# A change to a kernel

A Trainium2 kernel in Tile. Each change is traced through the code before it is run; then its result is given, and at the end why.

## The inputs

From the reference program:

~~~python
D_MODEL = 1024
BATCH = 1
SEQ = 1024
DEPTH = 1
CHUNK = 64
Q_BLOCK = 128
EPS = 1e-6
ATTN_HEADS = 16
HEAD_DIM = 64
Q_RANK = 256
KV_RANK = 128
IDX_HEADS = 16
IDX_DIM = 64
TOPK_MAX = 256
NUM_BUCKETS = 32
MAX_DISTANCE = 128
D_INNER = 2 * D_MODEL
SSD_HEADDIM = 64
SSD_HEADS = D_INNER // SSD_HEADDIM
SSD_GROUPS = 8
D_STATE = 128
CONV_W = 4
CONV_DIM = D_INNER + 2 * SSD_GROUPS * D_STATE
D_FF = -(-8 * D_MODEL // (3 * 256)) * 256
IN_SIZES = [Q_RANK, KV_RANK, IDX_DIM, IDX_HEADS, D_INNER, CONV_DIM, SSD_HEADS, D_MODEL, D_MODEL]
IN_COLS = int(sum(IN_SIZES))
IN_SPLITS = [int(v) for v in np.cumsum(IN_SIZES)[:-1]]
kernel_name = "hybrid_dsa_ssd_gated_block"
~~~

The reference program's inputs, by name, type and shape:

~~~text
x: float32 [1, 1024, 1024]
c: float32 [1, 1024]
positions: int32 [1, 1024]
ada_w: float32 [1024, 6144]
ada_b: float32 [6144]
pre_norm_mix: float32 [1024]
post_norm_mix: float32 [1024]
pre_norm_ffn: float32 [1024]
post_norm_ffn: float32 [1024]
w_in: float32 [1024, 8688]
q_norm: float32 [256]
kv_norm: float32 [128]
w_uq: float32 [256, 2048]
w_uv: float32 [16, 128, 64]
rel_bias: float32 [32, 16]
w_qidx: float32 [256, 1024]
kidx_norm: float32 [64]
conv_w: float32 [4, 4096]
conv_b: float32 [4096]
dt_bias: float32 [32]
a_log: float32 [32]
d_skip: float32 [32]
ssd_norm: float32 [2048]
w_o_attn: float32 [1024, 1024]
w_o_ssd: float32 [2048, 1024]
w_out: float32 [1024, 1024]
w_ffn_in: float32 [1024, 5632]
w_ffn_out: float32 [2816, 1024]
~~~

## The kernel

This version passes the check below. Parts that the changes do not touch are left out, as marked.

~~~python
import math
from contextlib import ExitStack, contextmanager
from itertools import zip_longest
import numpy as np
import concourse.bass as bass
import concourse.tile as tile
from concourse import mybir
F32 = mybir.dt.float32
F32R = mybir.dt.float32r
BF = mybir.dt.bfloat16
AF = mybir.ActivationFunctionType
OP = mybir.AluOpType
AX = mybir.AxisListType
P = 128
D = 1024
L = 1024
KT = D // P
NT = L // P
# ... lines 19 to 27 left out
QC = 256
# ... lines 29 to 35 left out
POA_BOTH = 5
# ... lines 37 to 39 left out
SK = 8
COLS = {}
# ... lines 42 to 53 left out
    def __call__(self, name, shape=None, dt=F32):
        return self.pool.tile(list(shape or (P, self.cols)), dt, name=name, tag=self.tag, bufs=self.slots)
def build(tc, a, dbg=None, stop=99, slots=None):
    nc = tc.nc
    V, S, G, T, SP = nc.vector, nc.scalar, nc.gpsimd, nc.tensor, nc.sync
# ... lines 59 to 61 left out
    con = ctx.enter_context(tc.tile_pool(name="con", bufs=1))
    sm = ctx.enter_context(tc.tile_pool(name="sm", bufs=2))
    wp = ctx.enter_context(tc.tile_pool(name="wp", bufs=2))
    vp = ctx.enter_context(tc.tile_pool(name="vp", bufs=1))
    H_ = Arena(ctx, tc, "H", n_slots["H"], 512)
    Q = Arena(ctx, tc, "Q", n_slots["Q"], 512)
    R = Arena(ctx, tc, "R", n_slots["R"], 1024)
    EV = Arena(ctx, tc, "EV", n_slots["EV"], 512)
# ... lines 70 to 89 left out
    def in_order(*engines, behind=False):
# ... lines 91 to 96 left out
        for i in traced[n:]:
            if i.engine in engines:
                if i.engine in prev:
                    tc.add_manual_dep(i, prev[i.engine], mybir.DependencyInfo(
# ... lines 101 to 104 left out
    def behind(ins):
        i = ins.ins
        if i.engine in barrier:
            tc.add_manual_dep(i, barrier[i.engine], mybir.DependencyInfo(
                mybir.DependencyClass.NoSync, mybir.DependencyReason.DATA), reason="behind")
        return i.name
    class Stream:
# ... lines 112 to 117 left out
        def tile(self, part, dt):
            return wp.tile([P, self.width, P], dt, name=self.tag + "raw hi lo".split()[part],
                           tag=self.tag + str(part), bufs=self.bufs[part])
        def load(self):
            src, kt = self.q[len(self.tiles)]
            raw, hi, lo = self.tile(0, F32), self.tile(1, F32R), self.tile(2, F32R)
            self.issue = behind(SP.dma_start(raw[:, :kt], src))
            self.hi = behind(S.activation(hi[:, :kt], raw[:, :kt], AF.Copy))
            self.lo = behind(self.eng[len(self.tiles) % len(self.eng)].tensor_tensor(lo[:, :kt], raw[:, :kt], f(hi[:, :kt]), op=OP.subtract))
            self.tiles.append((hi, lo))
# ... lines 128 to 134 left out
        raw, hi, lo = (wp.tile([P, 4, P], dt, name=tag, tag=tag, bufs=1)
                       for tag, dt in (("uraw", F32), ("uh", F32R), ("ul", F32R)))
        behind(SP.dma_start(raw, src))
        behind(S.activation(hi, raw, AF.Copy))
        behind(G.tensor_tensor(lo, raw, f(hi), op=OP.subtract))
# ... lines 140 to 145 left out
    def col(name, j=0, n=1):
        o, _ = COLS[name]
        return vec[:, o + j:o + j + n]
# ... lines 149 to 153 left out
    dsk = con.tile([P, 16], F32, name="dsk")
# ... lines 155 to 180 left out
        for pi, ((hi, lo), k0, ks) in enumerate(pcs):
# ... lines 182 to 187 left out
    def dense_steps(o, b, w, xs, n=6):
        i = 0
        for (hi, lo), k0, ks in w:
# ... lines 191 to 196 left out
    def wpieces(ks, n=4):
        return [(W.next(), 0, ks[i:i + n]) for i in range(0, len(ks), n)]
    def split_to(src, hi, lo, lo_eng=None):
        S.activation(hi, src, AF.Copy)
        (lo_eng or V).tensor_tensor(lo, src, f(hi), op=OP.subtract)
    def split(alloc, src, name, shape=None, lo_eng=None):
        hi = alloc(name + "h", shape, F32R)
# ... lines 204 to 226 left out
        (S if k in (1, 3, 5) else SP).dma_start(X0[k][0], a["xT"][k][:, half(0)])
# ... lines 228 to 253 left out
    def ada_slow(j):
        acc = sm.tile([P, P], F32, name="adas", bufs=4)
        ts = [wp.tile([P, 4, P], F32, name="adaw", tag="adaw", bufs=2) for h in range(2)]
        for h, t in enumerate(ts):
            tc.add_manual_dep(SP.dma_start(t, a["ada_w"][j - 16][:, 4 * h:4 * h + 4]).ins, ada_after[0], mybir.DependencyInfo(
                mybir.DependencyClass.NoSync, mybir.DependencyReason.DATA), reason="behind")
            behind(G.tensor_tensor(t, t, cs[:, 4 * h:4 * h + 4, None].to_broadcast([P, 4, P]), op=OP.mult))
# ... lines 261 to 264 left out
    rx, Hs, first = [None, None], [([None, None], [None, None]) for _ in range(KT)], {}
    def x_load(b, after):
        for k in range(KT):
            t = Q(f"x{k}")
            tc.add_manual_dep(SP.dma_start(t, a["xT"][k][:, half(b)]).ins, after, mybir.DependencyInfo(
                mybir.DependencyClass.NoSync, mybir.DependencyReason.DATA), reason="behind")
            X0[k][b] = t
    def x_squares(b, ks, sums):
        for k in ks:
# ... lines 274 to 278 left out
    def k_load(k, gate=None, after=None):
        raw = EV("p1raw", (P, 3, P))
        ts = [R(f"ada{k}", (P, 4, 256)) for _ in range(2)]
        if gate is not None:
            for t in (raw[:, 0], ts[0][:, 0], ts[1][:, 0]):
                S.activation(t[:, 0:1], gate[:, 0:1], AF.Copy)
        i = SP.dma_start(raw, a["w_p1"][k]).ins
        if after:
            tc.add_manual_dep(i, after, mybir.DependencyInfo(
                mybir.DependencyClass.NoSync, mybir.DependencyReason.DATA), reason="behind")
        for h in range(2):
            last = SP.dma_start(ts[h], a["ada_p"][k][h])
            if after:
                tc.add_manual_dep(last.ins, i.name, mybir.DependencyInfo(
                    mybir.DependencyClass.NoSync, mybir.DependencyReason.DATA), reason="behind")
# ... lines 294 to 302 left out
        V.tensor_tensor(X0[k][b], X0[k][b], rx[b], op=OP.mult)
    def k_h(k, b):
        x = X0[k][b]
        hi, lo = HB[b][k]
        i1 = S.activation(hi, x, AF.Identity, bias=mod[:, k:k + 1], scale=amul[:, k:k + 1])
        V.tensor_scalar(x, x, amul[:, k:k + 1], mod[:, k:k + 1], op0=OP.mult, op1=OP.add)
        i2 = (G if b and k > 1 else V).tensor_tensor(lo, x, f(hi), op=OP.subtract)
        if k == 7:
            barrier.update((i.ins.engine, i.ins.name) for i in (i1, i2))
# ... lines 312 to 319 left out
    def const_loads():
        behind(SP.dma_start(mask384, a["mask384"]))
        behind(SP.dma_start(dtb, a["dt_bias"][None, :].to_broadcast([P, 32])))
        behind(SP.dma_start(alb, a["a_log"][None, :].to_broadcast([P, 32])))
        for e in range(2):
            behind(SP.dma_start(dsk[64 * e:64 * e + 64],
                                a["d_skip"][e:e + 1, :].to_broadcast([64, 16])))
    SP.dma_start(ident, a["ident"])
    with in_order(*ORDERED):
        p = bank_d("warm")
        for i in range(WARM):
            T.matmul(p, ones, ones[:, None, :].to_broadcast([P, 4, P]), start=i == 0, stop=i == WARM - 1)
        sums = [None, None], [None, None]
        x_squares(0, range(2), sums[0])
        i = k_load(0, X0[1][0]).ins
        for k in (1, 2, 3):
            i = k_load(k, after=i.name).ins
# ... lines 337 to 343 left out
        S.activation(rx[0], pr0, AF.Copy)
# ... lines 345 to 379 left out
        S.activation(rx[1], pr1, AF.Copy)
# ... lines 381 to 383 left out
        i = k_load(5).ins
# ... lines 385 to 390 left out
        for k in range(5, KT):
            if k > 5:
                i = k_load(k).ins
# ... lines 394 to 413 left out
    ks8 = list(range(8))
# ... lines 415 to 417 left out
    QN = [([None, None], [None, None]) for _ in range(2)]
    KS = ([None, None], [None, None])
    lat = [[Q("lat") for b in BS] for t in range(4)]
    for t, pp in ((0, pp1[0]), (1, pp1[1]), (2, pp1[2]), (3, pmi)):
        for b in BS:
            if b:
                V.tensor_copy(lat[t][b], pp[b])
            else:
                S.activation(lat[t][b], pp[b], AF.Copy)
    misc = lat[3]
    for b in BS:
# ... lines 429 to 436 left out
        for t in range(2):
            V.scalar_tensor_tensor(raw[t], raw[t], col("q_norm", t), pr, op0=OP.mult, op1=OP.mult)
            QN[t][0][b], QN[t][1][b] = split(Q, raw[t], "qn", lo_eng=G)
            dump("qn", raw[t], (t, slice(None), half(b)))
    for b in BS:
# ... lines 442 to 445 left out
        V.scalar_tensor_tensor(kn[0:64], m[0:64], col("kidx_norm")[0:64], pr[0:64], op0=OP.mult, op1=OP.mult)
        hi, lo = Q("ksh", dt=F32R), Q("ksl", dt=F32R)
        for o in (0, 64):
            S.activation(hi[o:o + 64], kn[0:64], AF.Copy)
# ... lines 450 to 452 left out
    widx = con.tile([P, NT, 16], F32, name="widx")
    dt = con.tile([P, NT, 32], F32, name="dt")
    tmp = [R("dt_tmp", (P, 4, NT, 32)) for _ in range(2)]
    xd, e, q, pl = (tmp[0][:, i] for i in range(4))
    dA = tmp[1][:, 0]
    for b in BS:
# ... lines 459 to 463 left out
        V.tensor_tensor(xd[:, 4 * b:4 * b + 4], pt3[:, :, 64:96], dtb[:, None, :].to_broadcast([P, 4, 32]), op=OP.add)
    def dt_part():
        S.activation(e, xd, AF.Abs)
        i = S.activation(e, e, AF.Exp, scale=-1.0).ins.name
        nA = con.tile([P, 32], F32, name="nA")
        tc.add_manual_dep(S.activation(nA, alb, AF.Exp).ins, i, mybir.DependencyInfo(
            mybir.DependencyClass.NoSync, mybir.DependencyReason.DATA), reason="behind")
        V.tensor_scalar(q, e, 2.0, None, op0=OP.add)
        V.reciprocal(q, q)
        V.tensor_tensor(q, e, q, op=OP.mult)
        V.tensor_tensor(e, q, q, op=OP.mult)
# ... lines 475 to 477 left out
        V.scalar_tensor_tensor(pl, pl, 1.0, q, op0=OP.add, op1=OP.mult)
        V.tensor_scalar(pl, pl, 2.0, None, op0=OP.mult)
        V.scalar_tensor_tensor(dt, xd, 0.0, pl, op0=OP.max, op1=OP.add)
        V.scalar_tensor_tensor(dA, dt, -1.0, nA[:, None, :].to_broadcast([P, NT, 32]), op0=OP.mult, op1=OP.mult)
        pc = bank("pcum")
        pcv = pc[:, 0:256].rearrange("p (c t h) -> p c t h", c=NCH, t=2)
        dAv = dA.rearrange("p (c t) h -> p c t h", t=2)
        T.matmul(pc[:, 0:256], tri, dA.rearrange("p t h -> p (t h)"), start=True, stop=False)
        T.matmul(pcv[:, :, 1, :], ones, dAv[:, :, 0, :], start=False, stop=True)
# ... lines 487 to 493 stand in the diff
        decay = con.tile([P, NT, 32], F32, name="decay")
# ... lines 495 to 500 stand in the diff
        for b in BS:
            pa = bank("pacT")
            for t in range(4):
                T.transpose(pa[0:32, t * P:(t + 1) * P], acum[:, 4 * b + t, :], ident)
            for dst, fn in ((d_ac, AF.Copy), (d_ea, AF.Exp)):
                t = acT[b][0:32, 512 * (fn == AF.Exp):512 * (fn == AF.Exp) + 512]
                S.activation(t, pa[0:32], fn)
# ... lines 508 to 515 stand in the diff
    S.dma_start(rbias, a["rel_bias"])
    S.dma_start(rlast, a["rel_bias"][15:16, :].to_broadcast([32, 16]))
    V.tensor_tensor(rbias, rbias, rlast, op=OP.subtract)
    pb = bank("ptbl")
    T.matmul(pb[0:16, 0:384], rbias, onehot, start=True, stop=True)
    S.activation(tbl, pb[0:16, 0:384], AF.Copy)
    SP.dma_start(d_tbl, tbl)
    SP.dma_start(d_skew, d_tbl[:, None, :].to_broadcast([16, P, 384]))
    if stop <= 1:
# ... lines 525 to 527 left out
    acc = {i: (Q if i < 4 else R)(f"acc{i}") for i in range(QT0, NT)}
    for c in range(8):
# ... lines 530 to 534 left out
        for hh in range(2):
            o, oo = 64 * hh, 64 - 64 * hh
            qs = []
            for b in BS:
# ... lines 539 to 541 left out
                S.activation(t[o:o + 64, cl], pv, AF.Copy)
                V.tensor_tensor(t[oo:oo + 64, cl], pv, f(t[o:o + 64, cl]), op=OP.subtract)
                qs.append(t)
            qss.append(qs)
        for hh in range(2):
            qs = qss[hh]
            hd = 2 * c + hh
            for i in range(QT0, NT):
                n = (i + 1) * P
                st = qs[i // 4][:, (i % 4) * P:(i % 4 + 1) * P]
                rel = R("rel")
                for b in range(-(-n // 512)):
# ... lines 554 to 557 left out
                    S.activation(rel[:, 512 * b:512 * b + w_], pr[:, 0:w_], AF.Relu)
                ws = widx[:, i, hd:hd + 1]
                if hd == 0:
# ... lines 561 to 563 left out
    uvraw = [Q("uvraw") for _ in range(2)]
    for x, raw in enumerate(uvraw):
        SP.dma_start(raw.rearrange("p (a n) -> p a n", a=4), a["w_uv"][4 * x:4 * x + 4].rearrange("a p h n -> p a (h n)"))
    KVT = (R("kvth", dt=F32R), R("kvtl", dt=F32R))
    for b in BS:
# ... lines 569 to 571 left out
        V.scalar_tensor_tensor(kv, kv, col("kv_norm"), pr, op0=OP.mult, op1=OP.mult)
        split_to(kv, KVT[0][:, half(b)], KVT[1][:, half(b)], lo_eng=G)
        dump("kv", kv, (slice(None), half(b)))
    for x in range(2):
        uvp = split(Q, uvraw[x], "uv")
        for j in range(NT):
# ... lines 578 to 581 left out
            S.activation(t, pv, AF.Copy)
            SP.dma_start(d_v[4 * x:4 * x + 4, :, j, :].rearrange("a p n -> p a n"), t.rearrange("p (a n) -> p a n", a=4))
    TINY = 2.0 ** -126
    class Ranked:
        def __init__(self, tiles, eng):
            self.tiles, self.eng = tiles, eng
            self.n = [(i + 1) * P for i in tiles]
            for name in ("c", "ce", "cand", "cnt", "kk", "ks", "sg", "tm"):
                setattr(self, name, sm.tile([P, len(tiles)], F32, name=name + "_", tag=name + eng, bufs=1))
# ... lines 591 to 594 left out
        def count(self, op, at, eng):
            for x, y in self.rows():
# ... lines 597 to 600 left out
                else:
                    S.activation(jk, y, AF.Sign, scale=-1.0, bias=a_, accum_out=o)
        def take(self, eng):
# ... lines 604 to 607 left out
            else:
                E.tensor_tensor(tm, self.cnt, self.ks, op=OP.is_le)
            E.tensor_tensor(tm, tm, self.cand, op=OP.mult)
            E.tensor_tensor(self.c, self.c, tm, op=OP.max)
        def start(self):
            for (x, y), i in zip(self.rows(), self.tiles):
# ... lines 614 to 618 left out
            for x, y in self.rows():
# ... lines 620 to 622 left out
                V.tensor_scalar(self.ks[:, x:x + 1], self.kk[:, x:x + 1], -2.0, float(n), op0=OP.mult, op1=OP.add)
# ... lines 624 to 647 left out
        def mark(self):
# ... lines 649 to 652 left out
            for x, d in self.rows():
                eq, run = R("eq")[:, 0:self.n[x]], R("run")[:, 0:self.n[x]]
                V.tensor_scalar(eq, d, 0.0, None, op0=OP.is_equal)
                V.tensor_tensor_scan(run, eq, eq, 0.0, op0=OP.add, op1=OP.max)
                V.scalar_tensor_tensor(run, run, self.tm[:, x:x + 1], eq, op0=OP.is_le, op1=OP.mult)
                V.scalar_tensor_tensor(run, d, 0.0, run, op0=OP.is_gt, op1=OP.max)
                V.tensor_scalar(MK[self.tiles[x]], run, 1.0, -NEG, op0=OP.subtract, op1=OP.mult)
    mkp = con.tile([P, 4224], BF, name="mk", tag="mk")
    MK = {}
    o_ = 0
    for i in range(QT0, NT):
# ... lines 664 to 668 left out
    for _ in zip_longest(*(g.bits() for g in groups)):
# ... lines 670 to 672 left out
    if dbg is not None and "mk" in dbg:
        for i in MK:
            n = (i + 1) * P
            t = R("t")
# ... lines 677 to 682 left out
    def biases(hp, u):
# ... lines 684 to 686 left out
        for i in (2 * u, 2 * u + 1):
# ... lines 688 to 691 left out
            j = G.tensor_tensor(nm[:, :, 0:nw], att["nb"][:, :, 256 - nw:256], mk[:, None, :].to_broadcast([P, 2, nw]), op=OP.add)
            if hp == 0 and u in U_ORDER[:2]:
                tc.add_manual_dep(j.ins, W.lo, mybir.DependencyInfo(
                    mybir.DependencyClass.NoSync, mybir.DependencyReason.DATA), reason="behind")
            out.append(nm)
        return out
    def att_scores(u, uq, nms, out):
# ... lines 699 to 703 left out
        S.activation(qh, pq, AF.Copy, scale=qscale)
        V.scalar_tensor_tensor(ql, pq, qscale, f(qh), op0=OP.mult, op1=OP.subtract)
        QQ = (qh, ql)
        rr = sm.tile([P, 4], F32, name="rr", bufs=4)
        out["rr"] = rr
        yield
        for t in range(2):
# ... lines 711 to 716 left out
            for hh in range(2):
                st = [QQ[x][:, 256 * hh + 128 * t:256 * hh + 128 * t + 128] for x in range(2)]
                if u >= 2:
                    lg = R("lg")
                else:
                    if hh == 0:
                        pair = R("lg")
                    lg = pair[:, half(hh)]
                mx = sm.tile([P, 4], F32, name="mx", bufs=6)
# ... lines 726 to 733 left out
                if near > a_:
                    parts.append((a_, a_, near, MK[i][:, a_:near]))
                if a_:
                    parts.append((0, 0, a_, MK[i][:, 0:a_]))
                m = 3e38
                for x, (o_, s_, e_, add) in enumerate(parts):
                    V.tensor_tensor_reduce(lg[:, s_:e_], pb_[o_][:, s_ - o_:e_ - o_], add, op0=OP.add, op1=OP.min,
                                           scale=-1.0, scalar=m, accum_out=mx[:, x:x + 1])
# ... lines 742 to 745 left out
    def att_out(hp, u, vt, PR):
# ... lines 747 to 778 left out
        S.activation(rb, po[:, 256:512], AF.Copy)
# ... lines 780 to 782 left out
    def weave(x, nx, y, ny, z=iter(()), nz=0, lead=1):
# ... lines 784 to 794 left out
        for g in (x, y):
            for _ in g:
# ... lines 797 to 803 left out
    def attention(steps, beside, fill, nf):
        ahead = biases(*steps[0])
        for n, s_ in enumerate(steps + [None]):
            nxt = iter(())
            if s_ is not None:
                hp, u = s_
                if u == U_ORDER[0]:
                    vt = vp.tile([P, NT, P], F32, name="vt", bufs=1)
                    SP.dma_start(vt, d_v[hp])
                    att["w"] = small_weights(a["w_uq"][hp]), vt
                uq, vt = att["w"]
                PR = {}
                nms, ahead = ahead, biases(*steps[n + 1]) if n + 1 < len(steps) else None
# ... lines 817 to 822 left out
            order.append(out)
# ... lines 824 to 829 left out
            if s_ is not None:
                att["prev"] = (hp, u, vt, PR)
            beside()
    slow, late = iter(range(16, 48)), []
    def ada_next():
        next(sums, None)
        j = next(slow, None)
        if late and (j is None or len(late) > 2):
            ada_col(*late.pop(0))
        if j is not None:
            late.append(ada_slow(j))
# ... lines 841 to 845 left out
    def gate(c, dst, fn, scale=1.0):
        p = wide(c)
        for b in BS:
            t = EV("g")
            S.activation(t, p[b], fn, scale=scale)
            SP.dma_start(dst[:, half(b)], t)
    def conv(ch, dst):
        p = wide(17 + ch)
        ts = [EV("cv") for b in BS]
        for b in BS:
            S.activation(ts[b], p[b], AF.Identity, bias=col("conv_b", ch), scale=col("cw3", ch))
        for s, nm_ in ((1, "cw2"), (2, "cw1"), (3, "cw0")):
            w = col(nm_, ch)
# ... lines 859 to 868 left out
    KH = FT // 2
    d_t = dr.tile([4, 4, P, KH, P], F32, name="d_t")
    units = iter([(c, k0) for c in range(4) for k0 in (0, 4, 8)])
    sum_bufs = [wp.tile([P, 4, P], F32, name="adaw", tag="adaw", bufs=2) for _ in range(2)]
    both = vp.tile([P, NT, P], F32, name="vt", bufs=1)
    sum_bufs += [both[:, 0:4], both[:, 4:8]]
    def weight_sums(c, k0):
        n = min(4, KH - k0)
        b11, b12, b21, b22 = (x[:, 0:n] for x in sum_bufs)
        for x, t, o in ((b11, c, 0), (b12, 4 + c, 0), (b22, 4 + c, KH), (b21, c, KH)):
            tc.add_manual_dep(SP.dma_start(x, a["w_ffn_out"][t][:, o + k0:o + k0 + n]).ins, W.issue, mybir.DependencyInfo(
                mybir.DependencyClass.NoSync, mybir.DependencyReason.DATA), reason="behind")
# ... lines 881 to 886 left out
    def ssd_sums():
        for c in range(4):
            for k0 in (0, 4):
                x, y, z = (EV("wsum", (P, 4, P)) for _ in range(3))
                def load(d, t, o):
                    tc.add_manual_dep(SP.dma_start(d, a["w_o_ssd"][t][:, o + k0:o + k0 + 4]).ins, ada_after[0], mybir.DependencyInfo(
                        mybir.DependencyClass.NoSync, mybir.DependencyReason.DATA), reason="behind")
                def store(i, d):
                    SP.dma_start(d_s[i, c][:, k0:k0 + 4], d)
                load(x, c, 0)
                load(y, 4 + c, 0)
                load(z, 4 + c, SK)
# ... lines 899 to 907 left out
                load(x, c, SK)
# ... lines 909 to 918 left out
    def conv_steps(ch, dst):
# ... lines 920 to 922 left out
        def tap(t, p, b, s, nm_):
            c = col(nm_, ch)
# ... lines 925 to 927 left out
        def first(t, p, b):
            S.activation(t, p, AF.Identity, bias=col("conv_b", ch), scale=col("cw3", ch))
# ... lines 930 to 940 left out
        for b in BS:
            p, t = bank_d("pw"), EV("cv")
            for _ in dense_steps(p, b, w, Hs):
                if pend:
                    pend.pop(0)()
                yield
            pend.extend(lambda f_=f_, t=t, p=p, b=b: f_(t, p, b) for f_ in (first, others, end))
            pend.pop(0)()
            yield
    def gate_steps(c, dst):
        W.plan(col_tile(a["w_in"][c]))
        w = wpieces(ks8)
        for b in BS:
            p = bank_d("pw")
            yield from dense_steps(p, b, w, Hs)
            t = EV("g")
            S.activation(t, p, AF.Tanh, scale=0.5)
            SP.dma_start(dst[:, half(b)], t)
            yield
    def woven():
        for kind in WOVEN:
            if kind == "a":
                t = next(n_a)
                yield from gate_steps(49 + t, d_sga[t])
            else:
                tiles = group_tiles(next(n_x))
                for t in tiles:
                    yield from conv_steps(*t)
# ... lines 969 to 980 left out
    halved = col("conv_b", 0, 5 * 32)
    V.tensor_scalar(halved, halved, 0.5, None, op0=OP.mult)
    units = [(hp, u) for hp in range(8) for u in U_ORDER]
    fill = woven()
    with in_order(mybir.EngineType.PE):
        attention(units, ada_next, fill, [3] * 33)
        for _ in fill:
            pass
        while pend:
            pend.pop(0)()
    for _ in range(35):
        ada_next()
    state = con.tile([P, GROUPS, 256], F32, name="state", tag="mk")
    ysq = [Q("ysq") for b in BS]
    exps = [None]
    def ssd_in(c, g, out):
        hs = slice(4 * g, 4 * g + 4)
        cl = slice(QC * c, QC * c + QC)
        ld = R("ld", (P, 4, 256))
        bc, xs = ld[:, 0:2], ld[:, 2:4]
        SP.dma_start(bc, d_bc[g].rearrange("j p l -> p j l")[:, :, cl])
        SP.dma_start(xs, d_xs[2 * g:2 * g + 2].rearrange("j p l -> p j l")[:, :, cl])
        out["bc"], out["xs"] = bc, xs
        BT, CT = bc[:, 0], bc[:, 1]
        al = R("al", (P, 4, QC))
# ... lines 1006 to 1016 stand in the diff
        T.matmul(pcb[:, 256:384], BT[:, 128:256], CT[:, 128:256], start=True, stop=True)
# ... lines 1018 to 1024 stand in the diff
        for t in range(2):
            for j in range(2):
                T.transpose(px[:, 256 * t + 128 * j:256 * t + 128 * j + 128], xs[:, j, P * t:P * t + P], ident)
        X = Q("X", (P, 2, 4, 64))
        V.tensor_tensor(X, px.rearrange("p (t h n) -> p t h n", t=2, h=4),
                        dt[:, 2 * c:2 * c + 2, hs, None].to_broadcast([P, 2, 4, 64]), op=OP.mult)
        out["X"] = X
        yield
        if c < NCH - 1:
            pbn = bank("pbn")
            for t in range(2):
                T.transpose(pbn[:, P * t:P * t + P], BT[:, P * t:P * t + P], ident)
            bn = Q("bn", (P, 2, P))
            S.activation(bn.rearrange("p t n -> p (t n)"), pbn[:, 0:256], AF.Copy)
            Xd = Q("Xd", (P, 2, 4, 64))
            G.tensor_tensor(Xd, X, decay[:, 2 * c:2 * c + 2, hs, None].to_broadcast([P, 2, 4, 64]), op=OP.mult)
            out["bn"], out["Xd"] = bn, Xd
        yield
    def ssd_out(c, g, z):
        hs = slice(4 * g, 4 * g + 4)
        cl = slice(QC * c, QC * c + QC)
        X, M, xs, CT = z["X"], z["M"], z["xs"], z["bc"][:, 1]
        st = state[:, g]
        zy = (vp.tile([P, NT, P], F32, name="vt", bufs=1).rearrange("p (j x) n -> p j (x n)", j=4) if (4 * g + c) % 3 == 0
              else R("zy", (P, 4, 256)))
        zc, yt = zy[:, 0:2], zy[:, 2:4]
        SP.dma_start(zc, d_z[2 * g:2 * g + 2].rearrange("j p l -> p j l")[:, :, cl])
        if c:
            for e in range(2):
                SP.dma_start(yt[64 * e:64 * e + 64],
                             d_ea[c, hs].rearrange("(j e) l -> e j l", e=2)[e:e + 1].to_broadcast([64, 2, QC]))
        pyd = bank("pyd")
        for j in range(2):
            for e in range(2):
                o = pyd[64 * e:64 * e + 64, 256 * j:256 * j + 256]
                T.matmul(o, X[:, 0, 2 * j + e], M[j][:, e], start=True, stop=False, skip_group_check=True)
                T.matmul(o[:, 128:256], X[:, 1, 2 * j + e], M[2][:, 2 * j + e], start=False, stop=True, skip_group_check=True)
        if c < NCH - 1:
            pst = bank("pst")
            for t in range(2):
                T.matmul(pst[:, 0:256], z["bn"][:, t], z["Xd"][:, t].rearrange("p h n -> p (h n)"), start=t == 0, stop=t == 1)
        yield
        if c:
            pyo = bank("pyo")
            for j in range(2):
# ... lines 1070 to 1081 stand in the diff
        sq = Q("ysqt", (P, 2, 256))
        tc.add_manual_dep(S.activation(sq, yt, AF.Square).ins, exps[0][1], mybir.DependencyInfo(
            mybir.DependencyClass.NoSync, mybir.DependencyReason.DATA), reason="behind")
        for j in range(2):
            ya_ = ysq[c // 2][:, QC * (c % 2):QC * (c % 2) + QC]
            if g == 0 and j == 0:
                S.activation(ya_, sq[:, j], AF.Copy)
            else:
                V.tensor_tensor(ya_, ya_, sq[:, j], op=OP.add)
        if c == 0:
            S.activation(st, pst[:, 0:256], AF.Copy)
        elif c < NCH - 1:
            G.tensor_tensor(st.rearrange("p (h n) -> p h n", h=4), st.rearrange("p (h n) -> p h n", h=4),
                            cdec[:, c, hs, None].to_broadcast([P, 4, 64]), op=OP.mult)
            V.tensor_tensor(st, st, pst[:, 0:256], op=OP.add)
        yield
    YO = [[None] * SK for _ in range(8)]
    def y_raw(k, b):
        t = EV("yl")
        SP.dma_start(t, d_y[k][:, half(b)])
        return t
    def y_parts(i, j, src, where, scale=None, eng=V):
        hi, lo = where("yh", dt=F32R), where("yw", dt=F32R)
        if scale is None:
            ins = S.activation(hi, src, AF.Copy)
            eng.tensor_tensor(lo, src, f(hi), op=OP.subtract)
        else:
            ins = S.activation(hi, src, AF.Copy, scale=scale)
            V.scalar_tensor_tensor(lo, src, scale, f(hi), op0=OP.mult, op1=OP.subtract)
        YO[i][j] = hi, lo
        return ins.ins
    def y_load(ks, places):
        for k in ks:
            y_parts(1 + k // SK, k % SK, y_raw(k, 0), places(k), col("ssd_norm", k))
    def beside():
        AT = [([None, None], [None, None]) for _ in range(KT)]
        def at_load(b, ks, where):
            raws = [EV("atl") for k in ks]
            for t, k in zip(raws, ks):
                SP.dma_start(t, d_att[k][:, half(b)])
            return b, ks, where, raws
        def at_split(b, ks, where, raws):
            for t, k in zip(raws, ks):
                hi, lo = where("ath", dt=F32R), where("atl", dt=F32R)
                i = S.activation(hi, t, AF.Copy).ins
                for j in (ahead[0], *exps[0]):
                    tc.add_manual_dep(i, j, mybir.DependencyInfo(
                        mybir.DependencyClass.NoSync, mybir.DependencyReason.DATA), reason="behind")
                (G if k % 2 else V).tensor_tensor(lo, t, f(hi), op=OP.subtract)
                AT[k][0][b], AT[k][1][b] = hi, lo
        ahead = [None]
        def anchor(ins):
            ahead[0] = ins.ins.name
        def gate_run(t, b, w):
            p = bank_d("pw")
            yield from dense_steps(p, b, w, Hs)
            g = EV("g")
            anchor(S.activation(g, p, AF.Tanh, scale=0.5))
            SP.dma_start(d_gb[t][:, half(b)], g)
            yield
        def poa_run(t, b, w):
            ya = EV("ya")
            SP.dma_start(ya, d_sga[t][:, half(b)])
            p = bank_d("poa")
            yield from dense_steps(p, b, w, AT)
            i = V.scalar_tensor_tensor(ya, ya, 1.0, p, op0=OP.add, op1=OP.mult)
            SP.dma_start(d_ya[t][:, half(b)], ya)
            yield
        def two_tiles(src, ts):
            W.plan(col_tile(src[ts[0]]) + col_tile(src[ts[1]])[:1])
            return [wpieces(ks8), [(W.next(), 0, ks8[:4]), (small_weights(src[ts[1]][:, 4:8]), 0, ks8[4:])]]
        for t in range(6):
            yield from gate_steps(57 + t, d_gb[t])
        ld = at_load(0, range(AT_IN_Q), Q)
        w = two_tiles([a["w_in"][57 + t] for t in range(8)], (6, 7))
        yield from gate_run(6, 0, w[0])
        at_split(*ld)
        ld = at_load(0, range(AT_IN_Q, KT), H_)
        yield from gate_run(7, 0, w[1])
        at_split(*ld)
        ld = at_load(1, range(4), H_)
        yield from gate_run(6, 1, w[0])
        at_split(*ld)
        ld = at_load(1, range(4, KT), H_)
        yield from gate_run(7, 1, w[1])
        w = two_tiles(a["w_o_attn"], (0, 1))
        yield from poa_run(0, 0, w[0])
        at_split(*ld)
        yield from poa_run(1, 0, w[1])
        for i in range(2):
            yield from poa_run(i, 1, w[i])
        for ts, bs in [((t,), BS) for t in range(2, POA_BOTH)] + [(range(POA_BOTH, 8), (b,)) for b in BS]:
            for t in ts:
                W.plan(col_tile(a["w_o_attn"][t]))
                w = wpieces(ks8)
                for b in bs:
                    yield from poa_run(t, b, w)
            if bs == (0,):
                y_load(range(12), y_place)
    def y_place(k):
        return Q if k in Y_IN_Q else H_
    filler = beside() if stop != 3 else iter(())
    with in_order(mybir.EngineType.PE):
        prev = None
        for n, s_ in enumerate([(c, g) for g in range(GROUPS) for c in range(NCH)] + [None]):
            z = {}
            steps = ([ssd_in(*s_, z)] * 4 if s_ else []) + ([ssd_out(*prev)] * 3 if prev else [])
            k, nf = 0, 4 - n % 2
            for _ in range(0 if s_ else 4):
                next(filler, None)
# ... lines 1192 to 1197 left out
        for _ in filler:
# ... lines 1199 to 1207 left out
    gm = con.tile([P, 8], F32, name="gm")
    V.tensor_tensor(gm, mod[:, 16:24], col("post_mix", 0, 8), op=OP.mult)
    am2 = con.tile([P, 8], F32, name="am2")
    V.scalar_tensor_tensor(am2, mod[:, 32:40], 1.0, col("pre_ffn", 0, 8), op0=OP.add, op1=OP.mult)
    dm2 = con.tile([P, 4], F32, name="dm2")
    V.tensor_tensor(dm2, mod[:, 28:32], mod[:, 24:28], op=OP.subtract)
    gf = con.tile([P, 8], F32, name="gf")
    V.tensor_tensor(gf, mod[:, 40:48], col("post_ffn", 0, 8), op=OP.mult)
    after = {}
    def behind_merge(ins):
        i = ins.ins
        tc.add_manual_dep(i, after[i.engine], mybir.DependencyInfo(
            mybir.DependencyClass.NoSync, mybir.DependencyReason.DATA), reason="behind")
    def merge_in(t, b):
        sb, ld = EV("sgb"), EV("yal")
        for x, src in ((sb, d_gb), (ld, d_ya)):
            SP.dma_start(x, src[t][:, half(b)])
        return sb, ld
    def merge_gate(b, sb):
        V.scalar_tensor_tensor(sb, sb, 1.0, rys[b], op0=OP.add, op1=OP.mult)
    def merge_out(t, b, src, sb, ld, where=None):
        V.tensor_tensor(sb, src, sb, op=OP.mult)
        V.tensor_tensor(sb, sb, ld, op=OP.add)
        hi, lo = (where("mg", dt=F32R), where("mg", dt=F32R)) if where else in_r("mg")
        i1 = S.activation(hi, sb, AF.Copy).ins
        i2 = V.tensor_tensor(lo, sb, f(hi), op=OP.subtract).ins
        MG[b][t] = ([hi] * 2, [lo] * 2)
        after[i1.engine], after[i2.engine] = i1.name, i2.name
    def dense_some(o, w, xs, ks, first, last):
        for n, k in enumerate(ks):
            hi, lo = w[k // 4][0]
            for i, (wt, xi) in enumerate(((hi, 0), (hi, 1), (lo, 0))):
                T.matmul(o, wt[:, k % 4, :], xs[k][xi][0], start=first and n == 0 and i == 0,
                         stop=last and n == len(ks) - 1 and i == 2)
    def mixed(b, MG, out):
        mix, sacc, two = [], None, []
        for t in range(8):
            if b == 1 and t < 2:
                if t == 0:
                    for order in ((4, 5, 6, 7, 0, 1, 2), (0, 1, 2, 4, 5, 6, 7)):
                        p, w = bank_d("pot"), wpieces(ks8)
                        dense_some(p, w, MG, order, True, False)
                        two.append((p, w))
# ... lines 1251 to 1258 left out
            S.activation(mx_, p, AF.Copy, scale=0.5)
            S.activation(sq, p, AF.Square, scale=0.5)
# ... lines 1261 to 1263 left out
            mix.append(mx_)
# ... lines 1265 to 1267 left out
    def residual_steps(b, mix, sacc, x1, n=8):
# ... lines 1269 to 1271 left out
        sacc, xs = None, []
        def x_load(t):
            xs.append(Q("xr"))
            SP.dma_start(xs[t], a["xT"][t][:, half(b)])
        for t in range(min(8, n + 2)):
            x_load(t)
        for t in range(8):
            xr = xs[t]
# ... lines 1280 to 1282 left out
            if b == 0:
                behind_merge(j)
                tc.add_manual_dep(j.ins, W.lo, mybir.DependencyInfo(
                    mybir.DependencyClass.NoSync, mybir.DependencyReason.DATA), reason="behind")
# ... lines 1287 to 1292 left out
            x1.append(xr)
# ... lines 1294 to 1302 left out
    def modulated(src, t, hi, lo):
        m = mod[:, 24 + t:25 + t]
        i = S.activation(hi, src, AF.Identity, bias=m)
        return i, V.scalar_tensor_tensor(lo, src, m, f(hi), op0=OP.add, op1=OP.subtract)
# ... lines 1307 to 1329 left out
    def in_r(name):
        t = R(name, (P, 2, 512), F32R)
        return t[:, 0], t[:, 1]
    ws_ = a["w_o_ssd"]
    SRC = {1: [ws_[c][:, 0:SK] for c in range(4)], 2: [ws_[c][:, SK:16] for c in range(4)],
           3: [ws_[4 + c][:, SK:16] for c in range(4)], 4: d_s[3], 5: d_s[0], 6: d_s[1], 7: d_s[2]}
# ... lines 1336 to 1344 left out
    mk4 = con.tile([P, 4, 512], F32, name="mk4", tag="mk")
    vts = vp.tile([P, NT, P], F32, name="vt", bufs=1).rearrange("p (i k) n -> p i (k n)", i=2)
    p1s = [vts[:, 0], vts[:, 1]] + [wp.tile([P, 4, P], F32, name="p1s", tag="adaw", bufs=2).rearrange("p k m -> p (k m)")
                                    for _ in range(2)]
    u2s, u4s, banks, gates = [mk4[:, i] for i in range(4)], [], {}, {}
    def both_sums(k):
        def work(x):
            y21, y22 = x[:2]
            S.activation(y21, y21, AF.Copy, scale=col("ssd_norm", k))
            V.scalar_tensor_tensor(y21, y22, col("ssd_norm", SK + k), y21, op0=OP.mult, op1=OP.add)
            if k % 2 == 0:
                S2.append(R("s2", (P, 2, 512)))
# ... lines 1357 to 1361 left out
            else:
                V.scalar_tensor_tensor(s2, x[2], col("ssd_norm", k), y21, op0=OP.mult, op1=OP.subtract)
            y_parts(6, k, s2, Q)
            y_parts(5, k, y21, H_)
        return lambda: [y_raw(k, 1), y_raw(SK + k, 1)] + [y_raw(k, 0)] * (k > 3), work
    def last_sum(k):
        def work(x):
            s2 = S2[k // 2][:, k % 2]
            V.scalar_tensor_tensor(s2, x[0], col("ssd_norm", SK + k), s2, op0=OP.mult, op1=OP.add)
            y_parts(3, k, s2, H_)
        return lambda: (y_raw(SK + k, 0),), work
    def third_sum(k, where):
        def work(x):
            V.tensor_tensor(x[0], x[0], x[1], op=OP.subtract)
            y_parts(7, k, x[0], where, col("ssd_norm", k))
        return lambda: (y_raw(k, 0), y_raw(k, 1)), work
    def plain(i, k, b):
        return lambda: (y_raw(SK + k, b),), lambda x: y_parts(i, k, x[0], H_, col("ssd_norm", SK + k))
# ... lines 1380 to 1399 left out
    def ahead_of(x):
        if x in tasks and x not in loaded:
            loaded[x] = [load() for load, _ in tasks[x]]
    def ssd_step(x, nxt):
        i, c = x
        ahead_of(x)
        for (_, work), got in zip(tasks[x], loaded[x]):
# ... lines 1407 to 1454 left out
        for t, _ in enumerate(mixed(0, MG[0], out)):
# ... lines 1456 to 1462 left out
        for t, _ in enumerate(mixed(1, MG[1], out)):
# ... lines 1464 to 1467 left out
    def w_tile(part, name):
        return wp.tile([P, 4, P], F32, name=name, tag="w" + str(part), bufs=(n_slots["raw"], n_slots["hi"], n_slots["lo"])[part])
# ... lines 1470 to 1492 left out
    held, lower_n, sum_n, ahead = {}, [0], [0], [None]
    def sum_tile(name):
        tag, bufs = SUMS[sum_n[0] % 5]
        sum_n[0] += 1
        return wp.tile([P, 4, P], F32, name=name, tag=tag, bufs=bufs)
    def lower(t):
        ws = []
        for nm, h in (("a21", 0), ("a22", 1)):
            tag, bufs = LOWER[lower_n[0] % 5]
# ... lines 1502 to 1506 left out
    LOWER = [("w1", n_slots["hi"])] * 3 + [("adaw", 2)] * 2
    SUMS = [("w2", n_slots["lo"])] * 3 + [("uh", 1), ("ul", 1)]
# ... lines 1509 to 1513 left out
                both = vp.tile([P, NT, P], F32, name="vt", bufs=1)
# ... lines 1515 to 1535 left out
    def gate_up(t):
# ... lines 1537 to 1552 left out
        if t == 0:
            tc.add_manual_dep(i, ahead[0], mybir.DependencyInfo(
                mybir.DependencyClass.NoSync, mybir.DependencyReason.DATA), reason="behind")
        V.tensor_tensor(s2, s1, a11, op=OP.subtract)
# ... lines 1557 to 1569 left out
        V.tensor_tensor(a21, a11, a21, op=OP.subtract)
        product(p, w_parts(a21), "3", False)
        V.tensor_tensor(u1, p, u1, op=OP.add)
        V.tensor_tensor(a12, a12, s2, op=OP.subtract)
        product(p5, w_parts(a12), "22", False)
        V.tensor_tensor(g1, p5, g1, op=OP.add)
        S.activation(g1, g1, AF.Silu)
        V.tensor_tensor(g1, g1, u1, op=OP.mult)
        SP.dma_start(d_a[t][:, half(1)], g1)
        product(p, w_parts(a22), "4", False)
        ahead[0] = parts_last[0]
# ... lines 1581 to 1586 left out
    with in_order(mybir.EngineType.PE, behind=True):
# ... lines 1588 to 1595 left out
        for _ in fill:
# ... lines 1597 to 1600 left out
    vts = vp.tile([P, NT, P], F32, name="vt", bufs=1).rearrange("p (i k) n -> p i (k n)", i=2)
# ... lines 1602 to 1616 left out
    xs = [[] for _ in range(7)]
# ... lines 1618 to 1620 left out
    def held_to(ins):
        i = ins.ins
        if i.engine in last:
            tc.add_manual_dep(i, last[i.engine], mybir.DependencyInfo(
# ... lines 1625 to 1630 left out
    def parts(i, src, anchored=False):
        hi, lo = pair()
        xs[i].append((hi, lo))
        ins = S.activation(hi, src, AF.Copy)
        if anchored:
            held_to(ins)
        V.tensor_tensor(lo, src, f(hi), op=OP.subtract)
# ... lines 1638 to 1640 left out
        held_to(V.tensor_tensor(S2[k], x21, x22, op=OP.add))
        V.tensor_tensor(S2[k], S2[k], x11, op=OP.subtract)
# ... lines 1643 to 1669 left out
    ks = range(KH)
# ... lines 1671 to 1692 left out
        hi, lo = hi[:, 0:n], lo[:, 0:n]
        split_to(raw, hi, lo, lo_eng=G)
        return k0, (hi, lo)
    def whole(p, ws, xs, sl, start=True):
# ... lines 1697 to 1851 left out
~~~

## The check

Each version is built for the chip and then run in the instruction-level simulator with its race detector on. The run must end, and the outputs must be finite and agree with the reference within bounds. A version can fail by a data race, a semaphore race, a deadlock, NaN or inf, wrong values, a read of memory that it has not written, or a refusal by the build. The simulator fills memory that was never written with NaN and refuses most reads of bytes that still belong to an earlier tile. Tile gives a tile its slot at its first write; tiles of one tag take their slots in the order in which the code first writes them, while other ready work may be reordered; a deadlock over slots is found when the kernel is built.

## Change 1, to the kernel above

~~~diff
--- before.py
+++ after.py
@@ -487,7 +487,7 @@
         ptot = bank("ptot")
         T.matmul(ptot[:, 0:128], ones, dAv[:, :, 0, :], start=True, stop=False)
         T.matmul(ptot[:, 0:128], ones, dAv[:, :, 1, :], start=False, stop=True)
-        acum = con.tile([P, NT, 32], F32, name="acum")
+        acum = tmp[1][:, 2]
         V.tensor_copy(acum.rearrange("p t h -> p (t h)"), pc[:, 0:256])
         tot = tmp[1][:, 1, 0:NCH, :]
         V.tensor_copy(tot.rearrange("p c h -> p (c h)"), ptot[:, 0:128])
@@ -495,6 +495,8 @@
         V.tensor_tensor(decay.rearrange("p (c t) h -> p c t h", t=2), tot[:, :, None, :].to_broadcast([P, NCH, 2, 32]),
                         acum.rearrange("p (c t) h -> p c t h", t=2), op=OP.subtract)
         S.activation(decay, decay, AF.Exp)
+        nacum = con.tile([P, NT, 32], F32, name="acum")
+        V.tensor_scalar(nacum, acum, -1.0, None, op0=OP.mult)
         cdec = con.tile([P, NCH, 32], F32, name="cdec")
         S.activation(cdec, tot, AF.Exp)
         acT = [R("acT") for b in BS]
@@ -508,8 +510,8 @@
                 SP.dma_start(dst[2 * b:2 * b + 2].rearrange("c h l -> h c l"), t.rearrange("h (c l) -> h c l", c=2))
         dump("dt", dt)
         dump("acum", acum)
-        return acum, decay, cdec
-    acum, decay, cdec = dt_part()
+        return nacum, decay, cdec
+    nacum, decay, cdec = dt_part()
     bt = R("btmp", (P, 1024))
     onehot, rbias, rlast, tbl = bt[0:32, 0:384], bt[0:32, 384:400], bt[0:32, 400:416], bt[0:16, 512:896]
     S.dma_start(onehot, a["onehot"])
@@ -1006,11 +1008,12 @@
         SP.dma_start(al, d_ac[c, hs][None].to_broadcast([P, 4, QC]))
         late_ = Q("M")
         Mv = [al[:, 0:2], al[:, 2:4], late_.rearrange("p (h l) -> p h l", h=4)]
+        names = []
         for h in range(4):
             hd = 4 * g + h
-            S.activation(Mv[2][:, h], al[:, h, 128:256], AF.Relu, scale=-1.0, bias=acum[:, 2 * c + 1, hd:hd + 1])
-            S.activation(al[:, h], al[:, h], AF.Relu, scale=-1.0, bias=acum[:, 2 * c, hd:hd + 1])
-        exps[0] = [S.activation(m, m, AF.Exp, scale=-1.0).ins.name for m in (al, Mv[2])]
+            for m, x, t in ((Mv[2][:, h], al[:, h, 128:256], 1), (al[:, h], al[:, h], 0)):
+                names.append(S.activation(m, x, AF.Exp, bias=nacum[:, 2 * c + t, hd:hd + 1]).ins.name)
+        exps[0] = names[-2:]
         yield
         pcb = bank("pcb")
         T.matmul(pcb[:, 0:256], BT[:, 0:128], CT, start=True, stop=True)
@@ -1018,7 +1021,7 @@
         cbm = Q("cbm", (P, 384))
         V.tensor_tensor(cbm, pcb[:, 0:384], mask384, op=OP.mult)
         for m, cb in ((al, cbm[:, 0:256]), (Mv[2], cbm[:, 256:384])):
-            V.tensor_tensor(m, m, cb[:, None, :].to_broadcast(list(m.shape)), op=OP.mult)
+            V.scalar_tensor_tensor(m, m, 1.0, cb[:, None, :].to_broadcast(list(m.shape)), op0=OP.min, op1=OP.mult)
         out["M"] = Mv
         yield
         px = bank("px")
@@ -1070,12 +1073,12 @@
                 T.matmul(pyo[:, 256 * j:256 * j + 256], st[:, 128 * j:128 * j + 128], CT, start=True, stop=True)
             ytf = yt.rearrange("p j l -> p (j l)")
             V.tensor_tensor(ytf, ytf, pyo, op=OP.mult)
+        for j in range(2):
+            py = pyd[:, 256 * j:256 * j + 256]
+            V.scalar_tensor_tensor(py if c else yt[:, j, :], xs[:, j], dsk[:, 2 * g + j:2 * g + j + 1], py,
+                                   op0=OP.mult, op1=OP.add)
+        if c:
             V.tensor_tensor(ytf, ytf, pyd, op=OP.add)
-        else:
-            S.activation(yt.rearrange("p j l -> p (j l)"), pyd, AF.Copy)
-        for j in range(2):
-            V.scalar_tensor_tensor(yt[:, j, :], xs[:, j], dsk[:, 2 * g + j:2 * g + j + 1], yt[:, j, :],
-                                   op0=OP.mult, op1=OP.add)
         G.tensor_tensor(yt, yt, zc, op=OP.mult)
         SP.dma_start(d_y[2 * g:2 * g + 2].rearrange("j p l -> p j l")[:, :, cl], yt)
         yield
~~~

### Trace

1. The hunks in order.
- Hunk 1: `acum` moves from the `con` pool to `tmp[1][:, 2]`, a [P, 8, 32] fp32 view of an R tile.
- Hunk 2: adds `nacum` (con, name "acum", [P, 8, 32] fp32) = -`acum` on VectorE.
- Hunk 3: `dt_part` returns `nacum` in place of `acum`.
- Hunk 4: in `ssd_in`, the Relu and Exp pair becomes one Exp per head and half, with `bias=nacum[...]`. `exps[0]` takes the last two instruction names.
- Hunk 5: the mask multiply becomes `min(m, 1.0) * cb`.
- Hunk 6: in `ssd_out`, the D-skip term is added onto `pyd` in PSUM (c > 0) or written to `yt` (c = 0). The ScalarE copy out of `pyd` is removed.

2. Hunks 1 to 3, who writes `tmp[1][:, 2]`, and does it overlap anything? `tmp[1]` is (P, 4, 8, 32), which is 1024 columns. `dA` is index 0, `tot = tmp[1][:, 1, 0:NCH, :]` is index 1, and index 2 had no printed user. `V.tensor_copy(acum..., pc[:, 0:256])` fills all 256 columns before `decay`, `nacum` and the transposes read it. The transposes `acum[:, 4*b+t, :]` still read the positive-named `acum`, so `d_ac` and `d_ea` are unchanged. `tmp[1]` was already read up to `S.activation(cdec, tot, AF.Exp)`; it now lives until the last transpose. The first `acT` R tile is first written after the transposes of b = 0, while `tmp[1]` is held for b = 1. That needs one more live R slot at that point. `n_slots["R"]` is left out, but later code holds four `acc` tiles plus `rel` in R, so three slots exist. `con` has the same size as before. All printed uses of `acum` outside `dt_part` were the two replaced lines.

3. Hunk 4, the old arithmetic. `al[p, h, l]` is `d_ac[c, hs]` broadcast over partitions, so it is acum at position l of the 256-long chunk. The bias is acum at source position s (partition p, tile 2c or 2c+1). Old: Relu(acum[s] - acum[l]), then Exp with scale -1, gives exp(min(0, acum[l] - acum[s])). The argument of Exp was never positive.

4. The new arithmetic is exp(acum[l] - acum[s]) with no clamp before Exp. Order inside a head: `Mv[2][:, h]` reads `al[:, h, 128:256]` first, then `al[:, h]` is overwritten in place. This is the order of the code, and Tile tracks the write-after-read. For h = 0..3 each head touches only its own slice. `names[-2:]` are the h = 3 instructions, two ScalarE names, as `exps[0][1]` and `*exps[0]` expect. The manual edges are NoSync ordering edges only and point backwards in trace order, so by themselves they form no cycle.

5. Can the Exp argument be large and positive? `dA = dt * -1.0 * nA` with `nA = exp(a_log)` > 0 and `dt` a softplus > 0, so acum falls monotonically in a chunk. For l ≥ s the difference is ≤ 0, matching the old value. For l < s it is acum[l] - acum[s] = the sum of dt·A over positions l+1..s, positive. For t = 0, s runs 0..127 and l runs 0..255: the worst is l = 0, s = 127, a sum of 127 terms. For t = 1, s and l both run 128..255: again 127 terms. fp32 exp overflows above about 88.7, so overflow occurs once the mean dt·A of a head exceeds 88.7/127 ≈ 0.70.

6. Is that reached? The input draw `setup_inputs` is left out, so the values of `a_log` and `dt_bias` are not printed. With 32 heads, the usual SSD draw has A between 1 and 16 and a dt bias giving 0.001 to 0.1, plus a projected term `pt3[:, :, 64:96]` added in `xd`. A head with A = 16 needs mean dt of only 0.044; one with A = 8 needs 0.088. With a unit-variance projection and a bias near -3, mean softplus is near 0.08. There are 32 heads × 4 chunks × 2 halves = 256 such triangles, and one is enough. The passing code spending a separate Relu pass on this clamp fits a range that overflows. Overflow to +inf in `al` or `Mv[2]` is likely but depends on unprinted data.

7. Hunk 5, does the later min repair it? `scalar_tensor_tensor(m, m, 1.0, cb, op0=OP.min, op1=OP.mult)` computes min(m, 1)·cb. min(+inf, 1) = 1, and `cbm` is `pcb * mask384`, zero for l < s, so the product is 0, the same as the old 1·0. Where exp is finite, min(exp(d), 1) = exp(min(d, 0)), so final values agree with the old ones. The Trainium skill, "ScalarE: Activation LUTs", describes special results and clamping of out-of-range inputs by the table; whichever large value or inf results, the min removes it. The outputs would therefore be finite. The inf still stands in SBUF between the Exp and the min: it is written by ScalarE and read by VectorE as `m`. That is an inf on the way, and it arises in the first `ssd_in` whose head is steep enough.

8. Legality of hunk 5. `m` is [P, 4, 256] or [P, 4, 128], `cb` is broadcast to the same shape with a zero step. Both are SBUF, start at partition 0, three dims, fp32. The same form appears in `V.scalar_tensor_tensor(dA, dt, -1.0, nA[:, None, :].to_broadcast(...))`. `ActivationFunctionType.Exp` with a [P, 1] fp32 bias pointer is a legal operand.

9. Hunk 6, c = 0. For j = 0, 1: `yt[:, j, :] = xs[:, j] * dsk + pyd[:, 256j:256j+256]`. One PSUM tensor input, which the Trainium skill, "PSUM — Partial Sum Buffer", allows for VectorE. Both halves of `yt` are written before `G.tensor_tensor(yt, yt, zc)`. `ytf` is not touched as `if c:` is false. `pyd` is fully written: e = 0, 1 cover partitions 0..127 and j covers columns 0..511.

10. Hunk 6, c = 1..3. The output `py` is an fp32 write in place in PSUM, a 4-byte dtype. All matmuls into `pyd` precede it, and no matmul follows on that tile, so the written-bits are irrelevant; the next user of the bank begins with `start=True`. `ytf` is defined in the earlier `if c:` block of the same call. The result is yt·pyo + (xs·dsk + pyd), the old sum regrouped. Tile orders the PE writes, the VectorE read-write and the release of the bank. The removed ScalarE copy carried no manual edge.

11. Weighing. Slots, shapes, PSUM use and ordering close. The one fault is the unclamped Exp in `S.activation(m, x, AF.Exp, bias=nacum[...])`, whose argument above the diagonal reaches a 127-term sum of dt·A and is expected to pass 88.7 for some head. This is independent of schedule. The final values are cleaned by the min, so a pass remains possible if the data stay small or only outputs are tested, but the expected first failure is an inf produced on the way in `al` or `late_`.

Verdict before the run: it produces NaN or inf (chance of passing: 35 in 100).

### Result

The version produced NaN or inf.

~~~text
NonfiniteError: dt.float32@al_11949_set+640:[[1024, 128], [1, 128]]_acted has 349 nonfinite elements, 2.130126953125%
~~~

## Trying a fix

Steps 5 and 7 found it. In `al_11949`, offset 640 is `al[:, 2, 128:256]`, input of the `t` = 1 Exp; its 349 nonfinite results (2.13% of 128 × 128) precede the late `OP.min`. The difference must be clamped before Exp; VectorE can fuse subtraction and clamp.

~~~diff
--- before.py
+++ after.py
@@ -1009,10 +1009,9 @@
         late_ = Q("M")
         Mv = [al[:, 0:2], al[:, 2:4], late_.rearrange("p (h l) -> p h l", h=4)]
-        names = []
         for h in range(4):
             hd = 4 * g + h
             for m, x, t in ((Mv[2][:, h], al[:, h, 128:256], 1), (al[:, h], al[:, h], 0)):
-                names.append(S.activation(m, x, AF.Exp, bias=nacum[:, 2 * c + t, hd:hd + 1]).ins.name)
-        exps[0] = names[-2:]
+                V.tensor_scalar(m, x, nacum[:, 2 * c + t, hd:hd + 1], 0.0, op0=OP.add, op1=OP.min)
+        exps[0] = [S.activation(m, m, AF.Exp).ins.name for m in (al, Mv[2])]
         yield
         pcb = bank("pcb")
~~~

Every Exp now receives min(acum[l] - acum[s], 0), so no sum above the diagonal can overflow. The Relu pass stays off ScalarE, and the negated sums and PSUM skip addition remain. `Mv[2][:, h]` is filled before `al[:, h]` is overwritten. No tile is added. The later min is redundant but harmless. Remaining risks are VectorE's changed order against the manual edges, and a fault in `ssd_out` that the early stop hid. Chance of passing: 88 in 100.

The patched version passed the check.

The pass confirms that clamping before Exp removes the overflow. It cures the fault; the patched version was not run on a chip. "Every Exp now receives" is too wide: in `ssd_in` both do, but `S.activation(decay, decay, AF.Exp)` has no clamp and needs none, as its argument is not positive. The biased Exp per head is given up for eight VectorE clamps. No run tested the `pyd` hunk alone.

## Why change 1 failed

The deciding rule comes from the message: a nonfinite activation result stops the run at once, whatever a later instruction would make of it. Before the change, `AF.Relu, scale=-1.0` ahead of `AF.Exp, scale=-1.0` kept the argument from being positive.

By the code, min(+inf, 1.0) times a zero mask would be finite. What the chip's Exp returns for such large inputs, and what its min does with that, was not run.

The trace in hindsight. Steps 5 and 7 decided it, and they hold.

Step 6 rested on a guessed input draw; the result settles that the range is reached, already in a t = 1 triangle at h = 2. It also settles the doubt in step 11: intermediates are checked, not only outputs. Step 2 rested on the left-out `n_slots["R"]`, step 7 on the unprinted contents of `mask384`. The patched version keeps `acum` in `tmp[1][:, 2]` and the `pyd` rewrite of steps 9 and 10, and it passes with them. No second fault showed.

To carry over. When a clamp is moved from before an Exp to after it in a masked decay matrix, bound the Exp argument over the masked entries as well: in this check a positive sum above about 88.7 makes the activation's own result nonfinite, and the run fails there, whatever follows it.
